# A change to a kernel

A Trainium2 kernel in raw Bass. Each change is traced through the code before it is run; then its result is given, and at the end why.

## The inputs

From the reference program:

~~~python
D_MODEL = 1024
BATCH = 1
SEQ = 512
DEPTH = 2
DEC_BATCH = 1
DEC_SEQ = 64
PAST_LEN = 256
CHUNK = 64
Q_BLOCK = 128
N_EVEN = (DEPTH + 1) // 2
N_ODD = DEPTH // 2
DEEP_ALPHA = (2.0 * DEPTH) ** 0.25
DEEP_BETA = (8.0 * DEPTH) ** -0.25
EPS = 1e-6
D_FF = 2816
GDN_H = 4
GDN_DK = 128
GDN_DV = 128
GDN_CONV = 4
GDN_QKV = GDN_H * (2 * GDN_DK + GDN_DV)
MLA_H = 4
MLA_NOPE = 128
MLA_ROPE = 64
MLA_V = 128
MLA_Q_LORA = 256
MLA_KV_LORA = 128
MLA_SCALE = (MLA_NOPE + MLA_ROPE) ** -0.5
ROPE_THETA = 10000.0
OFF_Z = GDN_QKV
OFF_B = OFF_Z + GDN_H * GDN_DV
OFF_A = OFF_B + GDN_H
OFF_QA = OFF_A + GDN_H
OFF_KVA = OFF_QA + MLA_Q_LORA
IN_COLS = OFF_KVA + MLA_KV_LORA + MLA_ROPE
MIX_OUT = GDN_H * GDN_DV + MLA_H * MLA_V
S5_M = 16
S5_G = D_MODEL // S5_M
S5_P = 64
kernel_name = 'hybrid_streaming_gdn_mla_s5'
~~~

The reference program's inputs, by name, type and shape:

~~~text
x_prompt: float32 [1, 512, 1024]
x_sample: float32 [1, 64, 1024]
c_prompt: float32 [1, 1024]
c_sample: float32 [1, 1024]
cache_mla_latent: float32 [1, 1, 256, 128]
cache_mla_krope: float32 [1, 1, 256, 64]
state_gdn: float32 [1, 1, 4, 128, 128]
state_gdn_conv: float32 [1, 1, 3, 1536]
state_s5_re: float32 [1, 1, 64, 64]
state_s5_im: float32 [1, 1, 64, 64]
w_ada: float32 [2, 1024, 9216]
b_ada: float32 [2, 9216]
ln_g: float32 [2, 3, 1024]
ln_b: float32 [2, 3, 1024]
w_ff_in: float32 [2, 2, 1024, 5632]
w_ff_out: float32 [2, 2, 2816, 1024]
w_mix_in: float32 [1, 1024, 2504]
gdn_conv_w: float32 [1, 4, 1536]
gdn_a_log: float32 [1, 4]
gdn_dt_bias: float32 [1, 4]
gdn_norm_w: float32 [1, 128]
mla_q_norm: float32 [1, 256]
mla_w_q_b: float32 [1, 256, 768]
mla_kv_norm: float32 [1, 128]
mla_w_kv_b: float32 [1, 128, 1024]
w_mix_out: float32 [1, 1024, 1024]
s5_lambda_re: float32 [1, 64, 64]
s5_lambda_im: float32 [1, 64, 64]
s5_log_dt: float32 [1, 64]
s5_b_re: float32 [1, 64, 64, 16]
s5_b_im: float32 [1, 64, 64, 16]
s5_c_re: float32 [1, 64, 16, 64]
s5_c_im: float32 [1, 64, 16, 64]
s5_d: float32 [1, 1024]
s5_w_glu: float32 [1, 1024, 1024]
s5_w_out: float32 [1, 1024, 1024]
~~~

## The kernel

This version passes the check below. Parts that the changes do not touch are left out, as marked.

~~~python
from contextlib import ExitStack
import numpy as np
import concourse.bass as bass
from concourse import mybir
F32 = mybir.dt.float32
F32R = mybir.dt.float32r
ALU = mybir.AluOpType
ACT = mybir.ActivationFunctionType
AX = mybir.AxisListType
P = 128
D = 1024
KD = D // P
SEQ, DEC = 512, 64
TOKENS = SEQ + DEC
# ... lines 15 to 17 left out
HS = 12
ALPHA = (2.0 * 2) ** 0.25
EPS = 1e-6
BLOCK = 2048
# ... lines 22 to 32 left out
SUB = 8
NC = TOKENS // SUB
NCP = SEQ // SUB
# ... lines 36 to 67 left out
class Chain:
    def __init__(self, eng, sem):
        self.eng, self.sem, self.n = eng, sem, 0
    def step(self, ins):
        self.n += 1
        ins.then_inc(self.sem, 1)
        self.eng.wait_ge(self.sem, self.n)
def trunk(nc, i, o):
    stack = ExitStack()
    sem = lambda name: stack.enter_context(nc.semaphore(name))
# ... lines 78 to 80 left out
    W0 = A0 + 2 * HS * TOKENS * 4
    E0 = W0 + 6 * BLOCK * 4
    TOP = 229344
    class Region:
        def __init__(self, at, end):
            self.at, self.end = at, end
        def __call__(self, name, shape, dt=F32):
# ... lines 88 to 90 left out
            t = nc.alloc_sbuf_tensor_at(name, shape, dt, offset=self.at)
# ... lines 92 to 97 left out
    ra = Region(A0, W0)
    h_hi, h_lo = (ra(n, [P, HS, TOKENS], F32R) for n in ("h_hi", "h_lo"))
    rw = Region(W0, E0)
    w_raw = rw("w_raw", [P, NS, BLOCK])
    w_lo = nc.alloc_sbuf_tensor_at("w_lo", [P, NS, BLOCK], F32R, offset=W0)
    w_hi = rw("w_hi", [P, NS, BLOCK], F32R)
    re = Region(E0, TOP)
    ident = re("ident", [P, P])
# ... lines 106 to 121 left out
    uf = nc.alloc_sbuf_tensor_at("uf", [P, KD, TOKENS], F32, offset=A0)
    u_f32 = nc.alloc_sbuf_tensor_at("u_f32", [P, KD, TOKENS], F32, offset=U0 + KD * TOKENS * 4)
    def ln_scratch(n, at):
        hi = A0 + at * TOKENS * 4
        lo = hi + HS * TOKENS * 4
        return (nc.alloc_sbuf_tensor_at(f"sq{n}", [P, SQ, HALF], F32, offset=hi),
                nc.alloc_sbuf_tensor_at(f"ln_std{n}", [P, 2, HALF], F32, offset=lo),
                nc.alloc_sbuf_tensor_at(f"ln_rstd{n}", [P, 2, HALF], F32, offset=lo + TOKENS * 4))
    ln_tail = ln_scratch("_tail", SEGS[1][1])
    ln_front = (nc.alloc_sbuf_tensor_at("sq_front", [P, SQ, HALF], F32, offset=A0),
                nc.alloc_sbuf_tensor_at("ln_std_front", [P, 2, HALF], F32, offset=A0 + 2 * TOKENS * 4),
                nc.alloc_sbuf_tensor_at("ln_rstd_front", [P, 2, HALF], F32, offset=A0 + 3 * TOKENS * 4))
    def ln_tiles(n):
        return ln_front if n == 4 else ln_tail
    ada_w0 = nc.alloc_sbuf_tensor_at("ada_w0", [P, KD, KD, P], F32, offset=U0)
    ada_w1 = nc.alloc_sbuf_tensor_at("ada_w1", [P, KD, D], F32, offset=A0)
    ps = nc.alloc_psum_tensor("ps", [P, 8, 512], F32)
# ... lines 139 to 183 left out
    for name, count in STREAM:
        w_ = (SEGS[int(name[-1])][1] * P if name[:3] == "out" else KD * P if name in ("mix_out", "s5_out") else BLOCK)
# ... lines 186 to 192 left out
    def split_hi(act, g):
# ... lines 194 to 196 left out
        act.activation(w_hi[:, g % NS, 0:WIDTH[g]], w_raw[:, g % NS, 0:WIDTH[g]], ACT.Copy).then_inc(s_whi, 1)
# ... lines 198 to 410 left out
    def u_full(n):
        return uf if n == 4 else u_f32
    def u_scalar(act, n, a):
# ... lines 414 to 417 left out
        for k in range(KD):
# ... lines 419 to 422 left out
            if n != 4:
                wait_modulated(act, n, a, k)
                act.activation(half(u_hi, k, a), half(u_f32, k, a), ACT.Copy).then_inc(s_uhi, 1)
# ... lines 426 to 430 left out
    def wait_modulated(eng, n, a=1, k=KD - 1):
        eng.wait_ge(s_uf, ln_count(n, a, k))
        if a:
            eng.wait_ge(s_us, KD * n + k + 1)
# ... lines 435 to 571 left out
    ra = Region(A0, W0)
# ... lines 573 to 580 left out
    rows_b = Region(RM0, W0)
# ... lines 582 to 592 left out
    sqm = nc.alloc_sbuf_tensor_at("sqm", [P, 2, TOKENS], F32, offset=E1 + QT * TOKENS * 4)
    t2 = nc.alloc_sbuf_tensor_at("t2", [P, TOKENS], F32, offset=T2)
    t3 = nc.alloc_sbuf_tensor_at("t3", [P, TOKENS], F32, offset=T2 + TOKENS * 4)
    og = nc.alloc_sbuf_tensor_at("og", [P, HEADS, TOKENS], F32, offset=E1)
# ... lines 597 to 605 left out
    sets = [[ru2(n, [P, HEADS, P]) for n in names],
            [nc.alloc_sbuf_tensor_at(n + "2", [P, HEADS, P], F32, offset=at) for n, at in zip(names, places)]]
    assert RM0 + 2 * BYTES <= W0 and 2 * BYTES <= 2 * PADW * 4 and BYTES <= TOKENS * 4
    st = nc.alloc_sbuf_tensor_at("st", [P, 2, HEADS, P], F32, offset=KP0)
    uu = nc.alloc_sbuf_tensor_at("uu", [P, 2, HEADS, P], F32, offset=KP0 + 4096)
    rn = nc.alloc_sbuf_tensor_at("rn", [P, TOKENS], F32, offset=KP0 + 4096)
    rstd = nc.alloc_sbuf_tensor_at("rstd", [P, TOKENS], F32, offset=KP0 + 4096 + 2304)
# ... lines 613 to 623 left out
    ra3 = Region(A0 + QT * PADW * 4, W0)
# ... lines 625 to 682 left out
    def mix_in_scalar(act):
        def evacuate(r, m_, dst_p0, dst_p1, dst_s):
            src = pair(2 * r + m_)
            act.activation(dst_p0, src[:, 0:1, :], ACT.Copy)
            act.activation(dst_p1, src[:, 1:2, 0:SEQ - HALF], ACT.Copy)
            return act.activation(dst_s, src[:, 1:2, SEQ - HALF:HALF], ACT.Copy)
# ... lines 689 to 706 left out
        for b in range(4):
            split_hi(act, g_in + 8 + b)
            act.wait_ge(s_blk, g_in + 7 + b)
            for m_ in range(2):
                last = act.activation(halves(dest[2 * b + m_]), pair(2 * (b % 2) + m_), ACT.Copy)
            last.then_inc(s_evac, 1)
    def mix_in_vector(dve):
# ... lines 714 to 717 left out
        W = PADW - 3
        for b in range(6):
            split_lo(dve, g_in + b + 2)
            dve.wait_ge(s_evac, g_in + b + 1)
            for m_ in range(2):
# ... lines 723 to 725 left out
                for a in range(CONV):
                    wcol = cols[:, C_CONV + 4 * t + a:C_CONV + 4 * t + a + 1]
                    if a:
                        dve.wait_ge(s_conv, 4 * t + a)
                        ins = dve.scalar_tensor_tensor(out=ctmp[:, m_, 0:W], in0=xp[:, t, a:a + W],
                                                       scalar=wcol, in1=ctmp[:, m_, 0:W],
                                                       op0=ALU.mult, op1=ALU.add)
                    else:
                        ins = dve.tensor_scalar(ctmp[:, m_, 0:W], xp[:, t, 0:W], wcol, None, ALU.mult)
                    ins.then_inc(s_conv, 1)
# ... lines 736 to 740 left out
    def norms_scalar(act):
        act.wait_ge(s_qkv, QT)
        act.wait_ge(s_evac, g_in + 10)
        step = lambda ins, n_: (ins.then_inc(s_ga, 1), act.wait_ge(s_ga, n_))
# ... lines 745 to 758 left out
        step(act.activation(rows[32:36, :], gcum[0:4, :], ACT.Copy), 7)
# ... lines 760 to 764 left out
    def norms_vector(dve):
# ... lines 766 to 789 left out
        for j in range(10):
            dve.wait_ge(s_rb, j + 1)
            spread = pair(1 + j % 3)
            if j < 8:
                ins = dve.tensor_tensor(halves(qkv[:, j, :]), halves(qkv[:, j, :]), spread, ALU.mult)
            elif j == 8:
                for m_ in range(2):
                    ins = dve.scalar_tensor_tensor(out=halves(qa[:, m_, :]), in0=halves(qa[:, m_, :]),
                                                   scalar=cols[:, C_QN + m_:C_QN + m_ + 1], in1=spread,
                                                   op0=ALU.mult, op1=ALU.mult)
            else:
                ins = dve.scalar_tensor_tensor(out=halves(ckv[:, 0:TOKENS]), in0=halves(kvraw[:, :]),
                                               scalar=cols[:, C_KVN:C_KVN + 1], in1=spread,
                                               op0=ALU.mult, op1=ALU.mult)
            ins.then_inc(s_ru, 1)
# ... lines 805 to 809 left out
    def norms_tensor(pe):
# ... lines 811 to 819 left out
        for j in range(10):
            if j >= 3:
                pe.wait_ge(s_ru, j - 2)
            for a in range(2):
                m = pe.matmul(pair(1 + j % 3)[:, a, :], ident[0:10, j:j + 1].broadcast_to([10, P]),
# ... lines 825 to 828 left out
        for b, t0, n_ in BLK:
            m = pe.transpose(ps[0:n_, b // 4, (b % 4) * P:(b % 4) * P + P], rows[:, t0:t0 + n_], ident[:, :])
# ... lines 831 to 840 left out
    def gdn_tensor(pe):
        def gram(b, t0, n_):
# ... lines 843 to 850 left out
            for h in range(HEADS):
                m = pe.matmul(bank(0, P, n_)[:, h, :], ident[0:4, h:h + 1].broadcast_to([4, P]),
# ... lines 853 to 860 left out
            for i_, f in ((3, k), (4, v)):
                for h in range(HEADS):
                    m = pe.transpose(bank(i_, n_)[:, h, :], f(h), ident[:, :])
                m.then_inc(s_g1[w], 1)
        def first_product(b, n_, lv):
# ... lines 866 to 870 left out
            for h in range(HEADS):
                m = pe.matmul(bank(level_banks(w)[0], n_, n_)[:, h, :], cm[0:n_, h, 0:n_],
                              zi[0:n_, h, 0:n_] if lv else ident[0:n_, 0:n_], start=True, stop=True)
# ... lines 874 to 912 left out
    def gdn_scalar(act):
        for blocks in PAIRS_OF_BLOCKS:
# ... lines 915 to 925 left out
            for lv in range(1, LEVELS):
                for b, t0, n_ in blocks:
# ... lines 928 to 931 left out
                    act.activation(sets[w][5][0:n_, :, 0:n_], bank(level_banks(w)[0], n_, n_),
                                   ACT.Copy).then_inc(s_ys[w], 1)
            for b, t0, n_ in blocks:
                w, j = b % 2, b // 2
                act.wait_ge(s_uw[w], j + 1)
                act.activation(uv[0:n_, 4 * b:4 * b + 4, :], bank(3, n_), ACT.Copy)
                act.activation(wt[:, 4 * b:4 * b + 4, 0:n_], bank(4, P, n_), ACT.Copy).then_inc(s_bd[w], 1)
    def gdn_vector(dve):
        link = chains["dve"].step
        mask = lambda m_, n_: masks[0:n_, m_:m_ + 1, 0:n_].broadcast_to([n_, HEADS, n_])
        def scaled(b, t0, n_):
            w, j = b % 2, b // 2
            kp, vp, dl, xi, zi, ys, cm = sets[w]
            col = lambda kind, h: ctok[0:n_, b, 32 * kind + h:32 * kind + h + 1]
# ... lines 946 to 951 left out
            for h in range(HEADS):
                ins = dve.tensor_scalar(pt[0:n_, 4 * b + h, 0:n_], bank(0, n_, n_)[:, h, :], col(1, h), 0.0,
                                        ALU.subtract, ALU.min)
            ins.then_inc(s_dx[w], 1)
# ... lines 956 to 960 left out
            for h in range(HEADS):
                dve.tensor_scalar(kp[0:n_, h, :], bank(3, n_)[:, h, :], col(2, h), None, ALU.mult)
                dve.tensor_scalar(kd[0:n_, 4 * b + h, :], bank(3, n_)[:, h, :], col(3, h), None, ALU.mult)
                ins = dve.tensor_scalar(vp[0:n_, h, :], bank(4, n_)[:, h, :], col(0, h), None, ALU.mult)
            ins.then_inc(s_kv[w], 1)
            dve.wait_ge(s_de[w], 2 * j + 2)
            for h in range(HEADS):
                ins = dve.scalar_tensor_tensor(out=dl[0:n_, h, 0:n_], in0=bank(1, n_, n_)[:, h, :], scalar=col(0, h),
                                               in1=dl[0:n_, h, 0:n_], op0=ALU.mult, op1=ALU.mult)
            link(ins)
# ... lines 971 to 976 left out
        def start(b, n_):
# ... lines 978 to 980 left out
            one = ident[0:n_, 0:n_].rearrange("p (a c) -> p a c", a=1).broadcast_to([n_, HEADS, n_])
# ... lines 982 to 1040 left out
    def scan_vector(dve):
        all_blocks_done(dve)
        dve.memset(st[:, 0, :, :], 0.0).then_inc(s_st, 1)
        for c in range(9):
# ... lines 1045 to 1053 left out
            for h in range(HEADS):
                ins = dve.scalar_tensor_tensor(out=st[:, s, h, :], in0=st[:, s, h, :], scalar=ge[:, h, c:c + 1],
                                               in1=bank(4 + c % 2)[:, h, :], op0=ALU.mult, op1=ALU.add)
            ins.then_inc(s_st, 1)
# ... lines 1058 to 1064 left out
    def scan_scalar(act):
        act.activation(zg[:, :, :], zg[:, :, :], ACT.Silu).then_inc(s_zs, 1)
        for c in range(9):
# ... lines 1068 to 1070 left out
            act.activation(og[:, :, c * CH:c * CH + CH],
                           ps[:, 2 + c % 2, 0:HEADS * CH].rearrange("p (h t) -> p h t", h=HEADS),
                           ACT.Copy).then_inc(s_oc, 1)
    def onorm_scalar(act):
# ... lines 1075 to 1082 left out
        for h in range(HEADS):
# ... lines 1084 to 1086 left out
            act.activation(u_hi[:, h, :], og[:, h, :], ACT.Copy).then_inc(s_oh, 1)
    def onorm_tensor(pe):
# ... lines 1089 to 1096 left out
        for h in range(HEADS):
            if h == 3:
                pe.wait_ge(s_ru, 11)
            for a in range(2):
                m = pe.matmul(pair(1 + h % 3)[:, a, :], ident[0:4, h:h + 1].broadcast_to([4, P]),
# ... lines 1102 to 1149 left out
    def mla_tensor(pe):
# ... lines 1151 to 1181 left out
        for n in range(NU + 2):
# ... lines 1183 to 1202 left out
            if 1 <= n <= NU:
# ... lines 1204 to 1208 left out
                for t in range(-(-nk // P)):
                    w = min(P, nk - t * P)
                    mm = pe.transpose(ps[0:w, 2 + u % 2, t * P:t * P + nq], pp[0:nq, u % 2, t * P:t * P + w],
                                      ident[0:nq, 0:nq])
                mm.then_inc(s_tp, 1)
    def mla_scalar(act):
# ... lines 1215 to 1217 left out
        for m_ in range(2):
            act.activation(cq_hi[:, m_, :], qa[:, m_, :], ACT.Copy).then_inc(s_ch, 1)
        act.activation(ck_hi[:, :], ckv[:, :], ACT.Copy).then_inc(s_ch, 1)
        for m_ in range(6):
            act.wait_ge(s_mp if m_ < 5 else s_blk, m_ + 1 if m_ < 5 else g_mla + 1)
            dst = qn[:, m_, :] if m_ < 4 else qr[:, m_ - 4, :]
            act.activation(halves(dst), pair(m_ % 4), ACT.Copy).then_inc(s_me if m_ < 5 else s_evac, 1)
        split_hi(act, g_mla + 2)
        for h in range(HEADS):
            act.wait_ge(s_mp, 6 + h)
            act.activation(kn[:, h, :].rearrange("p (a t) -> p a t", a=2), ps[:, 2 * h:2 * h + 2, 0:KPAD // 2],
                           ACT.Copy).then_inc(s_me, 1)
        act.wait_ge(s_ol, 4)
        for t in range(7):
            act.wait_ge(s_mp if t < 6 else s_blk, 10 + t if t < 6 else g_mla + 2)
            act.activation(vt[:, t, :], ps[:, t, :], ACT.Copy).then_inc(s_me if t < 6 else s_evac, 1)
        split_hi(act, g_mla + 3)
        for n in range(NU + 2):
# ... lines 1236 to 1242 left out
            if 1 <= n <= NU:
# ... lines 1244 to 1250 left out
                ins = act.activation(ppt[:, u % 2, 0:full, 0:nq], src[:, 0:full, 0:nq], ACT.Copy)
                if nk % P:
                    ins = act.activation(ppt[0:nk % P, u % 2, full, 0:nq], src[0:nk % P, full, 0:nq], ACT.Copy)
                ins.then_inc(s_pc, 1)
            if n >= 2 and n % 4 == 1:
# ... lines 1256 to 1258 left out
                act.activation(u_hi[:, 4:8, q0:q0 + nq],
                               ps[:, 4 + gi % 2, 0:HEADS * nq].rearrange("p (h t) -> p h t", h=HEADS),
                               ACT.Copy).then_inc(s_oh, 1)
# ... lines 1262 to 1264 left out
            dve.wait_ge(s_ch, m_ + 1)
            dve.tensor_tensor(cq_lo[:, m_, :], qa[:, m_, :], cq_hi[:, m_, :].bitcast(F32),
                              ALU.subtract).then_inc(s_cl, 1)
        dve.wait_ge(s_ch, 3)
        dve.tensor_tensor(ck_lo[:, :], ckv[:, :], ck_hi[:, :].bitcast(F32), ALU.subtract).then_inc(s_cl, 1)
        split_lo(dve, g_mla + 2)
        split_lo(dve, g_mla + 3)
        dve.wait_ge(s_rope, 32)
        for j in range(2):
            dve.wait_ge(s_rp, j + 1)
            link(dve.tensor_tensor(halves(rtmp[:, :]), pair(j), halves(rope[:, 1, :]), ALU.mult))
            link(dve.tensor_tensor(qr[:, j, :], qr[:, j, :], rope[:, 0, :], ALU.mult))
            dve.tensor_tensor(qr[:, j, :], qr[:, j, :], rtmp[:, :], ALU.add).then_inc(s_kr, 1)
            dve.wait_ge(s_kr, j + 1)
        dve.wait_ge(s_rp, 4)
        link(dve.tensor_tensor(halves(kr[:, 0:TOKENS]), pair(2), halves(rope[:, 0, :]), ALU.mult))
        link(dve.tensor_tensor(halves(rtmp[:, :]), pair(3), halves(rope[:, 1, :]), ALU.mult))
        dve.tensor_tensor(kr[:, 0:TOKENS], kr[:, 0:TOKENS], rtmp[:, :], ALU.add).then_inc(s_kr, 1)
        for n in range(NU + 2):
            if n < NU:
                h, q0, nq, k0, nk = UNITS[n]
                dve.wait_ge(s_sc, n + 1)
                if q0 < SEQ:
                    link(dve.memset(ps[0:CH, n % 2, nk - CH:nk], -1e30))
                link(dve.tensor_reduce(sm[0:nq, 0, n:n + 1], ps[0:nq, n % 2, 0:nk], AX.X, ALU.max))
                dve.tensor_scalar(sm[0:nq, 1, n:n + 1], sm[0:nq, 0, n:n + 1], -MLA_SCALE, None,
                                  ALU.mult).then_inc(s_mx, 1)
            if 1 <= n <= NU:
                u = n - 1
                h, q0, nq, k0, nk = UNITS[u]
                dve.wait_ge(s_sx, u + 1)
                link(dve.reciprocal(sm[0:nq, 3, u:u + 1], sm[0:nq, 2, u:u + 1]))
                dve.tensor_scalar(pp[0:nq, u % 2, 0:nk], pp[0:nq, u % 2, 0:nk], sm[0:nq, 3, u:u + 1], None,
                                  ALU.mult).then_inc(s_pn, 1)
            if n >= 2 and n % 4 == 1:
                h, q0, nq, k0, nk = UNITS[n - 2]
                gi = (n - 2) // 4
                dve.wait_ge(s_oh, 4 + gi + 1)
                dve.tensor_tensor(u_lo[:, 4:8, q0:q0 + nq],
                                  ps[:, 4 + gi % 2, 0:HEADS * nq].rearrange("p (h t) -> p h t", h=HEADS),
                                  u_hi[:, 4:8, q0:q0 + nq].bitcast(F32), ALU.subtract).then_inc(s_ol, 1)
    def mix_tensor(pe):
        head(pe, "mix_in", 1)
        for b in range(2, 10):
            product(pe, "mix_in", b, 2, KD, u_hi, u_lo)
        norms_tensor(pe)
        gdn_tensor(pe)
        scan_tensor(pe)
        onorm_tensor(pe)
        mla_tensor(pe)
        pe.wait_ge(s_ol, 9)
        out_tensor(pe, "mix_out", 1, KD, u_hi, u_lo)
    def out_scalar(act, name, n):
        for b in range(KD - 2):
            split_hi(act, first[name] + b + 2)
            if n == 1 and b == 2:
                conditioning_scalar(act, s_in2, True)
        ln_scalar(act, name, n)
    def mix_scalar(act):
        act.wait_ge(s_ada_t, 4 * UNITS0)
        mix_in_scalar(act)
        norms_scalar(act)
        gdn_scalar(act)
        scan_scalar(act)
        onorm_scalar(act)
        mla_scalar(act)
        out_scalar(act, "mix_out", 1)
    def mix_vector(dve):
        dve.wait_ge(s_ada_t, 4 * UNITS0)
        mix_in_vector(dve)
        norms_vector(dve)
        gdn_vector(dve)
        scan_vector(dve)
        onorm_vector(dve)
        mla_vector(dve)
        gate_vector(dve, 1)
        out_vector(dve, "mix_out", 1)
        dve.wait_ge(s_out, 96)
    rp = Region(U0, A0)
    rot = rp("rot", [P, 2, PAIRS, NC])
# ... lines 1345 to 1351 stand in the diff
    rq = Region(A0 + HS * TOKENS * 4, SQ0 + HS * TOKENS * 4)
    eb = rq("eb", [P, 2, 2, 4, P])
    tz = [rq(f"tz{n}", [P, 8, P]) for n in range(2)]
    ta, tb = (rq(n, [P, 4, NC]) for n in ("ta", "tb"))
    rl = Region(SQ0 + HS * TOKENS * 4, W0)
    bz, zz = (rl(n, [P, 2, 4, NC]) for n in ("bz", "zz"))
    rs = Region(E1, E1 + 4 * TOKENS * 4)
    be = rs("be", [P, 2, 2, 4, P])
    rz = Region(E1 + 4 * TOKENS * 4, TOP)
    par = rz("par", [P, 5, PAIRS])
    sc = rz("sc", [P, 9, PAIRS])
    ah = rz("ah", [P, 2, PAIRS])
    steps = rz("steps", [P, 17 + NC])
    d_skip = rz("d_skip", [P, KD])
    d_diag = rz("d_diag", [P, KD, 16])
    bb = rz("bb", [P, 2, PAIRS, 16])
    MAT = 2 * 4 * (SUB + 1) * 16 * 4
    WM1 = rz.at
    pw = rz("pw", [P, 2, PAIRS, SUB + 1])
    c_par = rz("c_par", [P, 2, PAIRS, 16])
    pa, pb = (rz(n, [P, 4 * 9 * 16]) for n in ("pa", "pb"))
    WM0 = rz.at
    wm_new = rz("wm_new", [P, 2, 4, SUB + 1, 16])
    WM2 = rz.at
    rz.at += MAT
    be_new = nc.alloc_sbuf_tensor_at("be_new", [P, 2, 4, P], F32, offset=WM2)
    wm = [nc.alloc_sbuf_tensor_at(f"wm{n}", [P, 2, 4, SUB + 1, 16], F32, offset=at) for n, at in enumerate((WM0, WM1, WM2))]
    xx = rz("xx", [P, 2, 2, 4, NC + 1])
    fin = rz("fin", [P, 2, 2, PAIRS])
    LAG0 = (SUB - 1) * 16
    hst = rz("hst", [P, LAG0 + P])
# ... lines 1383 to 1388 stand in the diff
    s_par = sem("s5_parameters_loaded")
    s_pa = sem("s5_parameter_scalar")
    s_pv5 = sem("s5_parameter_vector")
    s_be = sem("s5_end_matrix_ready")
    s_bs = sem("s5_end_matrix_stored")
    s_bl = [sem(f"s5_end_matrix_loaded_{n}") for n in range(2)]
    s_ws = sem("s5_output_matrix_stored")
# ... lines 1396 to 1407 stand in the diff
    s_hc = sem("s5_lags_copied")
    s_hs = sem("s5_lags_stored")
    s_tz = [sem(f"s5_frame_matrix_loaded_{n}") for n in range(2)]
    s_yo = sem("s5_frame_output_ready")
    s_x5 = sem("s5_states_ready")
    s_t4 = sem("s5_state_output_ready")
    s_y3 = sem("s5_state_output_copied")
    s_y5 = sem("s5_output_ready")
    s_yg = sem("s5_gelu_ready")
    s_yh = sem("s5_gelu_hi_ready")
    s_yl = sem("s5_gelu_parts_ready")
    s_gs = sem("glu_sigmoid_ready")
    s_gh = sem("glu_hi_ready")
    s_gl = sem("glu_ready")
    s_s5v = sem("s5_vector_step")
    def s5_sync(sp):
        sp.wait_ge(s_bs, 16 * KD)
        for n in range(2):
            end_matrix_load(sp, n)
        sp.wait_ge(s_ws, 16 * KD)
        for n in range(3):
            output_matrix_load(sp, n)
        glu = lambda b: i["w_glu"][b, :, :]
# ... lines 1431 to 1437 stand in the diff
                    if n >= 3:
                        sp.wait_ge(s_t4, n - 2)
                        output_matrix_load(sp, n)
                    frame_matrix_load(sp, n)
                sp.wait_ge(s_y5, KD)
            g = g0 + b
            sp.wait_ge(s_blk, g - NS + 1)
            sp.dma_start(w_raw[:, g % NS, 0:WIDTH[g]], glu(b)).then_inc(s_raw[g % NS], 16)
        stream_load(sp, "s5_out", lambda b: i["w_s5_out"][b, :, :])
    def end_matrix_load(sp, n):
# ... lines 1448 to 1453 stand in the diff
        sp.wait_ge(s_hs, 16 * (n + 1))
        if n >= 2:
            sp.wait_ge(s_yo, n - 1)
        for j in range(SUB):
            sp.dma_start(tz[n % 2][16 * j:16 * j + 16, :, :],
                         lag_rows[n, :, 16 * j:16 * j + P].rearrange("(g c) x -> c g x", g=8)).then_inc(s_tz[n % 2], 16)
    C1 = 6.28125
    C2 = float(2 * np.pi - C1)
    BIG = 12582912.0
    CLIP = 3.1415925
    def turns(eng, link, a, r):
        link(eng.tensor_scalar(r, a, float(1 / (2 * np.pi)), BIG, ALU.mult, ALU.add))
        link(eng.tensor_scalar(r, r, BIG, None, ALU.subtract))
    def without_turns(eng, link, a, r):
        link(eng.scalar_tensor_tensor(out=a, in0=r, scalar=-C1, in1=a, op0=ALU.mult, op1=ALU.add))
        link(eng.scalar_tensor_tensor(out=a, in0=r, scalar=-C2, in1=a, op0=ALU.mult, op1=ALU.add))
        link(eng.tensor_scalar(a, a, -CLIP, CLIP, ALU.max, ALU.min))
    def one(v):
        return v.rearrange("p (q j) -> p q j", j=1)
    def power_row(a, w):
        return steps[:, a:a + w].rearrange("p (q j) -> p q j", q=1).broadcast_to([P, PAIRS, w])
    def s5_gpsimd(pool):
        pool.wait_ge(s_ada_t, 4 * ADA_UNITS)
        for dst, src in ((par[:, :, :], i["s5_par"]), (steps[:, :], i["steps"]), (b_par[:, :, :, :], i["s5_b"]),
                         (c_par[:, :, :, :], i["s5_c"]), (d_skip[:, :], i["s5_d"])):
            pool.dma_start(dst, src).then_inc(s_par, 16)
        for n in range(KD):
            pool.wait_ge(s_be, n + 1)
            pool.dma_start(end_matrices[n, :, :, :, :], be_new[:, :, :, :]).then_inc(s_bs, 16)
            pool.wait_ge(s_w5, n + 1)
            pool.dma_start(output_matrices[n, :, :, :, :, :], wm_new[:, :, :, :, :]).then_inc(s_ws, 16)
        pool.wait_ge(s_x5, KD)
        for n, k in enumerate(("s5_p", "s5_s")):
            pool.dma_start(o[k], fin[:, n, :, :]).then_inc(s_out, 16)
    def s5_parameter_stages_vector(dve):
        link = chains["s5"].step
        lr, li = par[:, 0, :], par[:, 1, :]
        theta = par[:, 2, :]
        dt, lrdt, th, k1, cr, ci, den, t0, radius = (sc[:, n, :] for n in range(9))
        tt = lambda out, a, b, op: dve.tensor_tensor(out, a, b, op)
        W = SUB + 1
        p3 = lambda t, w: t[:, 0:PAIRS * w].rearrange("p (q j) -> p q j", j=w)
        def one_frame():
            dve.wait_ge(s_ada_t, 4 * ADA_UNITS)
            dve.wait_ge(s_par, 16 * 5)
            dve.wait_ge(s_pa, 1)
            link(dve.tensor_scalar(lr, lr, -1e-4, None, ALU.min))
            link(tt(lrdt, lr, dt, ALU.mult))
            link(tt(th, li, dt, ALU.mult))
            turns(dve, link, th, t0)
            without_turns(dve, link, th, t0)
            link(tt(p3(ang, W), one(th).broadcast_to([P, PAIRS, W]), power_row(0, W), ALU.mult))
            link(tt(pw[:, 0, :, :], one(lrdt).broadcast_to([P, PAIRS, W]), power_row(0, W), ALU.mult))
            turns(dve, link, ang[:, :], rnd[:, :])
            without_turns(dve, link, ang[:, :], rnd[:, :])
            dve.tensor_copy(theta, p3(ang, W)[:, :, SUB]).then_inc(s_pv5, 1)
        def powers():
            dve.wait_ge(s_pa, 4)
            dve.wait_ge(s_pv5, 1)
            link(tt(pw[:, 1, :, :], pw[:, 1, :, :], pw[:, 0, :, :], ALU.mult))
            link(dve.tensor_copy(radius, pw[:, 0, :, SUB]))
            link(tt(pw[:, 0, :, :], pw[:, 0, :, :], p3(rnd, W), ALU.mult))
        def input_matrix():
            ar, ai = pw[:, 0, :, 1], pw[:, 1, :, 1]
            link(tt(den, lr, lr, ALU.mult))
            link(tt(k1, li, li, ALU.mult))
            link(tt(den, den, k1, ALU.add))
            link(dve.reciprocal(den, den))
            link(dve.tensor_scalar(t0, ar, -1.0, None, ALU.add))
            link(tt(cr, t0, lr, ALU.mult))
            link(tt(k1, ai, li, ALU.mult))
            link(tt(cr, cr, k1, ALU.add))
            link(tt(cr, cr, den, ALU.mult))
            link(tt(ci, ai, lr, ALU.mult))
            link(tt(k1, t0, li, ALU.mult))
            link(tt(ci, ci, k1, ALU.subtract))
            link(tt(ci, ci, den, ALU.mult))
            crb, cib = (one(v).broadcast_to([P, PAIRS, 16]) for v in (cr, ci))
            tq, tr = (t[:, 0:PAIRS * 16].rearrange("p (q c) -> p q c", c=16) for t in (pa, pb))
            tt(bb[:, 0, :, :], b_par[:, 0, :, :], crb, ALU.mult)
# ... lines 1534 to 1538 left out
        def last_states():
            ar, ai, h_re, h_im = pw[:, 0, :, SUB], pw[:, 1, :, SUB], par[:, 3, :], par[:, 4, :]
# ... lines 1541 to 1548 left out
            link(dve.tensor_reduce(sc[:, 3, 0:16], ident[:, :].rearrange("p (g m) -> p m g", g=8), AX.X, ALU.add))
# ... lines 1550 to 1565 left out
        def end_matrix(n):
            if n:
                dve.wait_ge(s_bs, 16 * n)
            outer(n, SUB, bb, ALU.subtract, ALU.add,
                  [be_new[:, z, :, :].rearrange("p q (j c) -> p q j c", c=16) for z in range(2)], s_be)
        def output_matrix(n):
            if n:
                dve.wait_ge(s_ws, 16 * n)
            outer(n, SUB + 1, c_par, ALU.add, ALU.subtract, [wm_new[:, z, :, :, :] for z in range(2)], s_w5)
        def turning_angles():
            dve.memset(bp[:, :, :, :], 0.0).then_inc(s_pv5, 1)
            link(tt(rot[:, 1, :, :], one(theta).broadcast_to([P, PAIRS, NC]), power_row(17, NC), ALU.mult))
# ... lines 1578 to 1582 left out
        def decay():
            link(dve.tensor_copy(rho[:, :, :], one(radius).broadcast_to([P, PAIRS, NC])))
# ... lines 1585 to 1593 left out
    def s5_parameter_stages_scalar(act):
        step = lambda ins, n_: (ins.then_inc(s_pa, 1), act.wait_ge(s_pa, n_))
# ... lines 1596 to 1599 left out
        def powers():
            act.wait_ge(s_pv5, 1)
            a3 = ang[:, :].rearrange("p (q j) -> p q j", j=SUB + 1)
            r3 = rnd[:, :].rearrange("p (q j) -> p q j", j=SUB + 1)
# ... lines 1604 to 1607 left out
        def input_pairs():
            act.wait_ge(s_pv5, 2)
            for z in range(2):
                for h in range(2):
                    rows_ = slice(64 * h, 64 * h + 64)
                    act.activation(bp[rows_, z, :, 16 * h:16 * h + 16], bb[rows_, z, :, :], ACT.Copy).then_inc(s_bp, 1)
# ... lines 1614 to 1617 left out
            step(act.activation(rot[:, 0, :, :], rot[:, 0, :, :], ACT.Sin, scale=-1.0,
                                bias=cols[:, C_HPI:C_HPI + 1]), 6)
        return {"out20": {1: time_step, 2: powers}, "out21": {1: input_pairs, 5: frame}}
    def s5_vector(dve):
        link = chains["s5"].step
        tt = lambda out, a, b, op: dve.tensor_tensor(out, a, b, op)
        def states(n):
            r, q = n % 2, slice(4 * n, 4 * n + 4)
            co, si = rot[:, 0, q, :], rot[:, 1, q, :]
            e_re, e_im = (ps[:, 2 + z, 0:4 * NC].rearrange("p (q c) -> p q c", q=4) for z in range(2))
            dve.wait_ge(s_e5, n + 1)
            tt(bz[:, 0, :, :], e_re, co, ALU.mult)
            tt(ta[:, :, :], e_im, si, ALU.mult)
            tt(bz[:, 1, :, :], e_im, co, ALU.mult)
            tt(tb[:, :, :], e_re, si, ALU.mult).then_inc(s_ei, 1)
            dve.wait_ge(s_ei, n + 1)
            tt(bz[:, 0, :, :], bz[:, 0, :, :], ta[:, :, :], ALU.add)
            link(tt(bz[:, 1, :, :], bz[:, 1, :, :], tb[:, :, :], ALU.subtract))
            link(tt(bz[:, :, :, NCP], bz[:, :, :, NCP], ah[:, :, q], ALU.add))
            for z in range(2):
                ins = dve.tensor_tensor_scan(zz[:, z, :, :].rearrange("p q c -> p (q c)"),
                                             rho[:, q, :].rearrange("p q c -> p (q c)"),
                                             bz[:, z, :, :].rearrange("p q c -> p (q c)"), 0.0, ALU.mult, ALU.add)
            link(ins)
            if n >= 2:
                dve.wait_ge(s_t4, n - 1)
            x_re, x_im = (xx[:, r, z, :, 1:NC + 1] for z in range(2))
            tt(x_re, zz[:, 0, :, :], co, ALU.mult)
            tt(ta[:, :, :], zz[:, 1, :, :], si, ALU.mult)
            tt(x_im, zz[:, 1, :, :], co, ALU.mult)
            link(tt(tb[:, :, :], zz[:, 0, :, :], si, ALU.mult))
            tt(x_re, x_re, ta[:, :, :], ALU.subtract)
            link(tt(x_im, x_im, tb[:, :, :], ALU.add))
            dve.tensor_copy(fin[:, 0, :, q], xx[:, r, :, :, NCP])
            link(dve.tensor_copy(fin[:, 1, :, q], xx[:, r, :, :, NC]))
            dve.tensor_copy(xx[:, r, :, :, NCP], par[:, 3:5, q]).then_inc(s_x5, 1)
            dve.wait_ge(s_x5, n + 1)
        def low(k):
            dve.wait_ge(s_yh, k + 1)
            tt(u_lo[:, k, :], uf[:, k, :], u_hi[:, k, :].bitcast(F32), ALU.subtract).then_inc(s_yl, 1)
        link(dve.memset(xx[:, :, :, :, 0:1], 0.0))
        dve.wait_ge(s_pa, 6)
        for n in range(KD):
            states(n)
        dve.wait_ge(s_h5, KD)
        for k in range(KD):
            low(k)
        g0 = first["glu"]
        for b in range(4):
            for m_ in range(2):
                k = 2 * b + m_
                dve.wait_ge(s_gs, k + 1)
                if m_ == 1:
                    dve.nop().then_inc(s_evac, 1)
                link(tt(hf[:, m_, :], sg[:, m_, :], uf[:, k, :], ALU.mult))
                dve.tensor_copy(glu_hi(k), hf[:, m_, :]).then_inc(s_gh, 1)
                dve.wait_ge(s_gh, k + 1)
                tt(h_lo[:, k, :], hf[:, m_, :], glu_hi(k).bitcast(F32), ALU.subtract).then_inc(s_gl, 1)
            dve.wait_ge(s_gl, 2 * b + 2)
            split_lo(dve, g0 + b + 2)
        gate_vector(dve, 4)
        out_vector(dve, "s5_out", 4)
        dve.wait_ge(s_out, 16 * STORES)
    def glu_hi(k):
        return h_hi[:, 8 + k, :] if k < 4 else h_lo[:, 4 + k, :]
    def s5_scalar(act):
        def gelu(u):
            act.wait_ge(s_y5, u + 1)
            act.activation(uf[:, u, :].rearrange("p (c a s) -> p a s c", a=2, s=SUB // 2),
                           ps[:, 6:8, 0:4 * NC].rearrange("p a (s c) -> p a s c", s=SUB // 2),
                           ACT.Gelu_apprx_tanh).then_inc(s_yg, 1)
        def high(k):
            act.wait_ge(s_yg, k + 1)
            act.activation(u_hi[:, k, :], uf[:, k, :], ACT.Copy).then_inc(s_yh, 1)
        def end_matrix_copy(n):
            act.wait_ge(s_et, n + 1)
            if n >= 2:
                act.wait_ge(s_e5, n - 1)
            act.activation(eb[:, n % 2, :, :, :].rearrange("p z q c -> p z (q c)"), ps[:, 2:4, :],
                           ACT.Copy).then_inc(s_eb, 1)
# ... lines 1698 to 1719 stand in the diff
                act.wait_ge(s_y5, u - 1)
            for a in range(2):
                ins = act.activation(
# ... lines 1723 to 1738 stand in the diff
                gelu(n - 1)
            if n + 2 < KD:
                frames_copy(n + 2)
        act.wait_ge(s_x5, KD)
        for k in range(3):
            high(k)
        output_copy(KD - 1)
        for k in range(3, KD - 1):
            high(k)
        gelu(KD - 1)
        high(KD - 1)
        g0 = first["glu"]
        for b in range(4):
            act.wait_ge(s_blk, g0 + b + 1)
            for m_ in range(2):
                if b >= 1:
                    act.wait_ge(s_gl, 2 * b + m_ - 1)
                ins = act.activation(halves(sg[:, m_, :]), pair(2 * (b % 2) + m_), ACT.Sigmoid)
                ins.then_inc(s_gs, 1)
            act.wait_ge(s_gs, 2 * b + 2)
            split_hi(act, g0 + b + 2)
        out_scalar(act, "s5_out", 4)
    def s5_tensor(pe):
        def end_matrix_turn(n):
            pe.wait_ge(s_bl[n % 2], 16 * (n // 2 + 1))
            if n >= 1:
                pe.wait_ge(s_ei, n)
            for z in range(2):
                for q in range(4):
                    m = pe.transpose(ps[:, 2 + z, q * P:q * P + P], be[:, n % 2, z, q, :], ident[:, :])
# ... lines 1769 to 1774 stand in the diff
                pe.matmul(out, bp[:, 0, 4 * n + q, :], powers_of[0], start=True, stop=False)
# ... lines 1776 to 1798 stand in the diff
                    q, h = g // 2, g % 2
                    m = pe.matmul(ps[64 * h:64 * h + 64, 2 + z, q * NC:q * NC + NC],
                                  eb[:, r, z, q, 64 * h:64 * h + 64], u2[:, r, g, :], start=True, stop=True)
            m.then_inc(s_e5, 1)
        def frame_output(n):
            r = n % 2
            pe.wait_ge(s_tz[r], 16 * SUB * (n // 2 + 1))
            if n >= 1:
                pe.wait_ge(s_y3, n)
            for g in range(8):
                m = pe.matmul(ps[0:NC, 4 + g % 2, (g // 2) * P:(g // 2) * P + P], u2[:, r, g, :], tz[r][:, g, :],
                              start=g < 2, stop=False)
            m.then_inc(s_yo, 1)
        def state_output(u):
            r = u % 2
            pe.wait_ge(s_x5, u + 1)
            for q in range(4):
                for z in range(2):
                    for h in range(2):
                        rows_ = slice(64 * h, 64 * h + 64)
                        m = pe.matmul(ps[0:NC, 4 + h, q * P:q * P + P], xx[rows_, r, z, q, 0:NC],
                                      wm[u % 3][rows_, z, q, 1:SUB + 1, :].rearrange("p j c -> p (j c)"),
                                      start=False, stop=q == 3 and z == 1)
            m.then_inc(s_t4, 1)
        def output_turn(u):
            pe.wait_ge(s_y3, u + 1)
            if u >= 1:
                pe.wait_ge(s_yg, u)
            for s in range(SUB):
                m = pe.transpose(ps[:, 6 + s // 4, (s % 4) * NC:(s % 4) * NC + NC], y3[0:NC, u % 2, s, :],
                                 ident[0:NC, 0:NC])
# ... lines 1830 to 1853 stand in the diff
        for b in range(1, 4):
            product(pe, "glu", b, 2, KD, u_hi, u_lo)
        pe.wait_ge(s_gl, KD)
        out_tensor(pe, "s5_out", 4, KD, glu_hi, lambda k: h_lo[:, k, :])
    constant_loads = [(ident[:, :], i["ident"]), (mean_w[:, :], i["mean_w"]), (masks[:, :, :], i["masks"]),
                      (swap[:, :, :], i["swap"]), (onecol[:, :], i["onecol"]), (b_ada[:, :, :], i["b_ada"]),
                      (ln_g[:, :, :], i["ln_g"]), (ln_b[:, :, :], i["ln_b"]), (cols[:, :], i["cols"])]
    chains = {}
    block = stack.enter_context(nc.Block())
    @block.sync
    def _(sp):
        ada_sync(sp)
        ffn_sync(sp, 0)
        mix_sync(sp)
        ffn_sync(sp, 1)
        ffn_sync(sp, 2)
        s5_sync(sp)
        ffn_sync(sp, 3)
    @block.gpsimd
    def _(pool):
        ada_load(pool, 0, UNITS0, 0)
        u_gpsimd(pool, 0)
        ada_load(pool, 0, UNITS0, 1)
        u_gpsimd(pool, 1)
        mix_gpsimd(pool)
        pool.wait_ge(s_ol, 9)
        pool.dma_start(c_act[:, :, :], i["c"]).then_inc(s_in2, 16)
        ada_load(pool, UNITS0, ADA_IN[2, 0], 0)
        u_gpsimd(pool, 2)
        ada_load(pool, UNITS0, ADA_IN[2, 0], 1)
        ada_load(pool, ADA_IN[2, 0], ADA_UNITS, 0)
        u_gpsimd(pool, 3)
        ada_load(pool, ADA_IN[2, 0], ADA_UNITS, 1)
        s5_gpsimd(pool)
        u_gpsimd(pool, 5)
        for a in range(2):
            for k in range(KD):
                pool.wait_ge(s_x, KD * (NMOD - 1) + KD * a + k + 1)
                pool.dma_start(half(o["y"], k, a), half(x, k, a)).then_inc(s_out, 16)
        pool.wait_ge(s_out, 16 * (2 * KD + STORES))
    @block.scalar
    def _(act):
        chains["act"] = Chain(act, s_act)
        act.dma_start(x[:, :, :], i["x"]).then_inc(s_cst, 16)
        for dst, src in constant_loads:
            act.dma_start(dst, src).then_inc(s_cst, 16)
        conditioning_scalar(act, s_in, False)
        for b in range(2):
            split_hi(act, b)
        for a in range(2):
            u_scalar(act, 0, a)
        ffn_scalar(act, 0)
        mix_scalar(act)
        ffn_scalar(act, 1)
        ffn_scalar(act, 2)
        s5_scalar(act)
        ffn_scalar(act, 3)
    @block.vector
    def _(dve):
        chains["dve"] = Chain(dve, s_dve)
        chains["s5"] = Chain(dve, s_s5v)
        ada_vector_first(dve)
        scale_vector(dve, 0)
        for b in range(2):
            split_lo(dve, b)
        for k in range(KD):
            u_sample(dve, 0, k)
        ffn_vector(dve, 0)
        mix_vector(dve)
        dve.wait_ge(s_ada_c, 2)
        ffn_vector(dve, 1)
        ffn_vector(dve, 2)
        s5_vector(dve)
        ffn_vector(dve, 3)
    @block.tensor
    def _(pe):
        ada_tensor_first(pe)
        ffn_tensor(pe, 0)
        mix_tensor(pe)
        ffn_tensor(pe, 1)
# ... lines 1934 to 1989 left out
def shape_constants():
# ... lines 1991 to 2013 left out
    steps = np.tile(np.concatenate([arange(9), arange(7, -1, -1), arange(NCP), arange(DEC // SUB)]).astype(float32),
                    (P, 1))
    return {"steps": steps, "ident": eye(P, dtype=float32), "mean_w": np.full((P, P), 1.0 / D, float32), "masks": masks,
            "swap": swap, "onecol": onecol, "rope": rope, "blockdiag": bd.reshape(P, P)}
def kernel(**inputs):
# ... lines 2019 to 2039 left out
    a["w_in"] = np.ascontiguousarray(w.reshape(4, FT, P, BLOCK))
# ... lines 2041 to 2045 left out
    aps = {k: nc.dram_tensor(f"in_{k}", v.shape, mybir.dt.from_np(v.dtype), kind="ExternalInput").ap()
           for k, v in a.items()}
    outs = {k: nc.dram_tensor(f"out_{k}", s, F32, kind="ExternalOutput").ap() for k, s in OUTS.items()}
# ... lines 2049 to 2052 left out
~~~

## The check

Each version is built for the chip and then run in the instruction-level simulator with its race detector on. The run must end, and the outputs must be finite and agree with the reference within bounds. A version can fail by a data race, a semaphore race, a deadlock, NaN or inf, wrong values, a read of memory that it has not written, or a refusal by the build. The simulator fills memory that was never written with NaN and refuses most reads of bytes that still belong to an earlier tile.

## Change 1, to the kernel above

~~~diff
--- before.py
+++ after.py
@@ -1345,7 +1345,7 @@
     rho = rp("rho", [P, PAIRS, NC])
     bp = rp("bp", [P, 2, PAIRS, 32])
     S_SLOT = (first["glu"] + 2) % NS
-    u3 = nc.alloc_sbuf_tensor_at("u3", [P, 2, 8, P], F32, offset=W0 + S_SLOT * BLOCK * 4)
+    us = nc.alloc_sbuf_tensor_at("us", [P, 2, SUB, NC], F32, offset=W0 + S_SLOT * BLOCK * 4)
     y3 = nc.alloc_sbuf_tensor_at("y3", [P, 2, SUB, P], F32, offset=W0 + (NS + S_SLOT) * BLOCK * 4)
     SQ0 = A0 + SEGS[1][1] * TOKENS * 4
     u2 = Region(A0 + KD * TOKENS * 4, SQ0)("u2", [P, 2, 8, NC])
@@ -1383,6 +1383,7 @@
     b_par = nc.alloc_sbuf_tensor_at("b_par", [P, 2, PAIRS, 16], F32, offset=WM0)
     ang = nc.alloc_sbuf_tensor_at("ang", [P, PAIRS * (SUB + 1)], F32, offset=WM2)
     rnd = nc.alloc_sbuf_tensor_at("rnd", [P, PAIRS * (SUB + 1)], F32, offset=WM2 + 1152)
+    frame_rows = nc.dram_tensor("frame_rows", [KD, P, SUB, NC], F32, kind="Internal").ap()
     lag_rows = nc.dram_tensor("lag_rows", [KD, P, LAG0 + P], F32, kind="Internal").ap()
     end_matrices = nc.dram_tensor("end_matrices", [KD, P, 2, 4, P], F32, kind="Internal").ap()
     output_matrices = nc.dram_tensor("output_matrices", [KD, P, 2, 4, SUB + 1, 16], F32, kind="Internal").ap()
@@ -1396,12 +1397,11 @@
     s_wl = [sem(f"s5_output_matrix_loaded_{n}") for n in range(3)]
     s_bp = sem("s5_input_pairs_ready")
     s_w5 = sem("s5_output_matrix_ready")
-    s_t3 = sem("s5_frames_turned")
     s_u3 = sem("s5_frames_copied")
+    s_fs = sem("s5_frames_stored")
     s_et = sem("s5_end_matrix_turned")
     s_eb = sem("s5_end_matrix_copied")
-    s_t2 = sem("s5_frames_regrouped")
-    s_u2 = sem("s5_frames_regrouped_copied")
+    s_u2 = [sem(f"s5_frames_loaded_{n}") for n in range(2)]
     s_e5 = sem("s5_end_input_ready")
     s_ei = sem("s5_end_input_read")
     s_h5 = sem("s5_lags_ready")
@@ -1431,7 +1431,10 @@
         g0 = first["glu"]
         for b in range(4):
             if b == 2:
+                frames_load(sp, 0)
                 for n in range(KD):
+                    if n + 1 < KD:
+                        frames_load(sp, n + 1)
                     if n >= 2:
                         sp.wait_ge(s_et, n - 1)
                         end_matrix_load(sp, n)
@@ -1448,6 +1451,15 @@
         sp.dma_start(be[:, n % 2, :, :, :], end_matrices[n, :, :, :, :]).then_inc(s_bl[n % 2], 16)
     def output_matrix_load(sp, n):
         sp.dma_start(wm[n % 3][:, :, :, :, :], output_matrices[n, :, :, :, :, :]).then_inc(s_wl[n % 3], 16)
+    def frames_load(sp, n):
+        sp.wait_ge(s_u3, n + 1)
+        sp.dma_start(frame_rows[n, :, :, :], us[:, n % 2, :, :]).then_inc(s_fs, 16)
+        sp.wait_ge(s_fs, 16 * (n + 1))
+        if n >= 2:
+            sp.wait_ge(s_yo, n - 1)
+        for j in range(SUB):
+            sp.dma_start(u2[16 * j:16 * j + 16, n % 2, :, :],
+                         frame_rows[n, :, SUB - 1 - j, :].rearrange("(g c) x -> c g x", g=8)).then_inc(s_u2[n % 2], 16)
     def frame_matrix_load(sp, n):
         sp.wait_ge(s_hc, n + 1)
         sp.dma_start(lag_rows[n, :, :], hst[:, :]).then_inc(s_hs, 16)
@@ -1698,22 +1710,14 @@
         def lag_copy(n):
             if n:
                 act.wait_ge(s_hs, 16 * n)
+            act.wait_ge(s_h5, n + 1)
             act.activation(hst[:, LAG0:LAG0 + P], ps[:, 0, 4 * NC:4 * NC + P], ACT.Copy).then_inc(s_hc, 1)
         def frames_copy(n):
-            act.wait_ge(s_t3, n + 1)
+            wait_modulated(act, 4, 1, n)
             if n >= 2:
-                act.wait_ge(s_t2, n - 1)
-            for a in range(2):
-                ins = act.activation(u3[0:NC, n % 2, :, 64 * a:64 * a + 64].rearrange("p g (s m) -> p g s m", m=16),
-                                     ps[0:NC, a, :].rearrange("p (s g m) -> p g s m", s=4, g=8), ACT.Copy)
-            ins.then_inc(s_u3, 1)
-        def regrouped_copy(n):
-            act.wait_ge(s_t2, n + 1)
-            act.wait_ge(s_h5, n + 1)
-            if n >= 2:
-                act.wait_ge(s_yo, n - 1)
-            act.activation(u2[:, n % 2, :, :].rearrange("p (a g) c -> p a (g c)", a=2), ps[:, 0:2, 0:4 * NC],
-                           ACT.Copy).then_inc(s_u2, 1)
+                act.wait_ge(s_fs, 16 * (n - 1))
+            act.activation(us[:, n % 2, :, :], uf[:, n, :].rearrange("p (c s) -> p s c", s=SUB),
+                           ACT.Copy).then_inc(s_u3, 1)
         def output_copy(u):
             act.wait_ge(s_t4, u + 1)
             if u >= 2:
@@ -1723,16 +1727,14 @@
                     y3[0:NC, u % 2, :, :].rearrange("p t (q a m) -> p t q a m", a=2, m=16)[:, :, :, a, :],
                     ps[0:NC, 4 + a, :].rearrange("p (q t m) -> p t q m", q=4, t=SUB), ACT.Copy)
             ins.then_inc(s_y3, 1)
+        frames_copy(0)
         end_matrix_copy(0)
-        frames_copy(0)
-        regrouped_copy(0)
         lag_copy(0)
         frames_copy(1)
         for n in range(KD):
             if n >= 1:
                 output_copy(n - 1)
             if n + 1 < KD:
-                regrouped_copy(n + 1)
                 lag_copy(n + 1)
                 end_matrix_copy(n + 1)
             if n >= 1:
@@ -1769,6 +1771,8 @@
             m.then_inc(s_et, 1)
         def lags(n):
             pe.wait_ge(s_wl[n % 3], 16 * (n // 3 + 1))
+            if n:
+                pe.wait_ge(s_hc, n)
             for q in range(4):
                 out = ps[32 * q:32 * q + 32, 0, 4 * NC:4 * NC + P]
                 powers_of = [wm[n % 3][:, z, q, 0:SUB, :].rearrange("p j c -> p (j c)") for z in range(2)]
@@ -1776,23 +1780,9 @@
                 pe.matmul(out[:, 0:16], ident[:, 32 * q:32 * q + 32], d_diag[:, n, :], start=False, stop=False)
                 m = pe.matmul(out, bp[:, 1, 4 * n + q, :], powers_of[1], start=False, stop=True)
             m.then_inc(s_h5, 1)
-        def frames_turn(n):
-            wait_modulated(pe, 4, 1, n)
-            if n >= 1:
-                pe.wait_ge(s_hc, n)
-            for j in range(SUB):
-                m = pe.transpose(ps[0:NC, j // 4, (j % 4) * P:(j % 4) * P + P],
-                                 uf[:, n, :].rearrange("p (c s) -> p s c", s=SUB)[:, SUB - 1 - j, :], ident[:, :])
-            m.then_inc(s_t3, 1)
-        def regroup(n):
-            pe.wait_ge(s_u3, n + 1)
-            for g in range(8):
-                m = pe.transpose(ps[:, g // 4, (g % 4) * NC:(g % 4) * NC + NC], u3[0:NC, n % 2, g, :],
-                                 ident[0:NC, 0:NC])
-            m.then_inc(s_t2, 1)
         def end_inputs(n):
             r = n % 2
-            pe.wait_ge(s_u2, n + 1)
+            pe.wait_ge(s_u2[r], 16 * SUB * (n // 2 + 1))
             pe.wait_ge(s_eb, n + 1)
             for z in range(2):
                 for g in range(8):
@@ -1830,24 +1820,18 @@
             m.then_inc(s_y5, 1)
         pe.wait_ge(s_evac, first["glu"])
         end_matrix_turn(0)
-        frames_turn(0)
         pe.wait_ge(s_bp, 4)
-        regroup(0)
         lags(0)
-        frames_turn(1)
         for n in range(KD):
             end_inputs(n)
             if n >= 1:
                 state_output(n - 1)
             if n + 1 < KD:
-                regroup(n + 1)
                 lags(n + 1)
                 end_matrix_turn(n + 1)
             if n >= 1:
                 output_turn(n - 1)
             frame_output(n)
-            if n + 2 < KD:
-                frames_turn(n + 2)
         state_output(KD - 1)
         output_turn(KD - 1)
         product(pe, "glu", 0, 2, KD, u_hi, u_lo, lambda k: pe.wait_ge(s_yl, k + 1))
~~~

### Trace

1. The diff in order.
- `u3` gives way to `us` `[P, 2, SUB, NC]`, at the same offset in the weight slot `S_SLOT`.
- `frame_rows`, `[KD, P, SUB, NC]`, is added in DRAM.
- `s_t3` and `s_t2` go, `s_fs` arrives, and `s_u2` becomes a pair.
- The sync engine gets `frames_load(sp, 0)` before its loop and `frames_load(sp, n + 1)` at the top of each trip, ahead of `end_matrix_load(sp, n)`.
- `frames_load` stores `us` to DRAM and then loads `u2` by eight DMAs.
- `lag_copy` takes over the `s_h5` wait. `frames_copy` now copies from `uf`, and `regrouped_copy` is dropped.
- The scalar engine's opening order becomes frames 0, end matrix 0, lag 0, frames 1.
- On the tensor engine `lags` gains a wait on `s_hc`, `frames_turn` and `regroup` go, and `end_inputs` waits on `s_u2[r]`.

2. Is `us` sound in size and place? It takes 2 × 8 × 72 × 4 = 4608 bytes of a slot of 2048 × 4 = 8192. Block `first["glu"] + 2` is the slot's next owner. Its load follows `sp.wait_ge(s_y5, KD)` on the sync queue, so it comes after every frame. The previous owner, block g0 - 1, feeds the last output product, and `wait_modulated(act, 4, 1, n)` waits on values normalised from that product. The layer norm lines are left out, so the semaphore chain itself cannot be quoted.

3. Is the regrouping the same mapping? Formerly `frames_turn` put time `SUB - 1 - j` of channel 16g + m at bank row c, and `regroup` turned that into `u2[16j + m, g, c]`. Now `us[p, s, c]` = uf[p, n, 8c + s], and the load takes `frame_rows[n, :, SUB - 1 - j, :]` through `"(g c) x -> c g x"` with g = 8. That gives u2[16j + m, g, x] = uf[16g + m, n, 8x + 7 - j]. For j = 0 both place step 7 in partitions 0 to 15. Shapes are [16, 8, 72] on both sides, partitions come from dim 0, and the last dim is contiguous. The values agree.

4. Are the new counts right? Store n adds 16 to `s_fs`, and `sp.wait_ge(s_fs, 16 * (n + 1))` precedes both the reload and the next store, so only one store is in flight at a time. This meets the DMA page of the Trainium skill, which says that a DMA reading what an earlier DMA wrote must wait for the full completion count. `frames_copy(2)` waits for 16, meaning store 0 has finished reading `us[:, 0]`. Each load adds 8 × 16 = 128 to its parity's `s_u2`, and `end_inputs` waits for `16 * SUB * (n // 2 + 1)`: 128 for n = 0 and 1, 256 for n = 2. Load 2 waits for `s_yo` ≥ 1, which `frame_output(0)` posts after the last read of slot 0. These close.

5. Is bank 0 still ordered for `lags`? Columns 288 to 415 are written. `lags(1)` waits for `s_hc` ≥ 1, posted when `lag_copy(0)` has read. `lag_copy(n)` waits for `s_h5` ≥ n + 1. Within the loop this closes. For `lags(0)` the old `regroup(0)` wait on `s_u3` tied it to the modulated activations; now only `s_evac`, `s_bp` and `s_wl[0]` stand ahead. Whether the layer norm statistics of the previous stage are still being read from bank 0 depends on left-out lines. This stays open and unproven.

6. Now progress. The sync engine's queue, as written: initial `end_matrix_load` 0 and 1, output matrices 0 to 2, glu blocks 0 and 1, then at b == 2 `frames_load(0)` and the loop.

First trip, n = 0: `frames_load(1)` needs `s_u3` ≥ 2. The scalar engine reaches `frames_copy(1)` after `end_matrix_copy(0)` (`s_et` ≥ 1, met by `end_matrix_turn(0)` on the initial load) and `lag_copy(0)` (`s_h5` ≥ 1). `frame_matrix_load(0)` then needs `s_hc` ≥ 1. It goes through.

7. Trip n = 1 on the sync engine: `frames_load(2)` needs `s_u3` ≥ 3, from `frames_copy(2)`, the last item of the scalar loop's trip 0. Ahead of it stand `lag_copy(1)` (`s_hs` ≥ 16 and `s_h5` ≥ 2) and `end_matrix_copy(1)` (`s_et` ≥ 2). The tensor engine's trip 0 runs `end_inputs(0)`, `lags(1)` and `end_matrix_turn(1)`, the last needing `s_bl[1]` ≥ 16, which the initial load supplies. `frame_output(0)` then posts `s_yo` = 1. Trip 1 goes through, `frame_matrix_load(1)` included.

8. Trip n = 2 on the sync engine. Its first item is `frames_load(sp, 3)`, whose first line is `sp.wait_ge(s_u3, n + 1)`, so `s_u3` ≥ 4. Only afterwards come `sp.wait_ge(s_et, 1)` and `end_matrix_load(sp, 2)`. Who posts the fourth `s_u3`?

`frames_copy(3)` does, at the end of the scalar loop's trip 1. Before it in that trip are `output_copy(0)`, `lag_copy(2)`, `end_matrix_copy(2)` and `gelu(0)`. `end_matrix_copy(2)` begins with `act.wait_ge(s_et, n + 1)`, so `s_et` ≥ 3. That increment is posted by `end_matrix_turn(2)` in the tensor engine's trip 1, whose first line is `pe.wait_ge(s_bl[n % 2], 16 * (n // 2 + 1))`: `s_bl[0]` ≥ 32.

9. Can `s_bl[0]` reach 32 in any other way? The printed increment is in `end_matrix_load`, on `s_bl[n % 2]`. Matrix 0 gave 16 before the loop, and matrix 1 went to `s_bl[1]`. The next on parity 0 is matrix 2, on the sync queue behind the blocked `frames_load(3)`. The cycle is therefore: sync waits for `frames_copy(3)`, the scalar engine waits for `end_matrix_turn(2)`, and the tensor engine waits for `end_matrix_load(2)` behind that same sync wait. All three wait in program order on their own queues, so timing cannot help.

Was it avoided earlier? In the old loop trip 2 of the sync engine opened with `sp.wait_ge(s_et, 1)` and `end_matrix_load(2)`, with nothing on `s_u3` ahead, so `s_bl[0]` reached 32.

10. The remaining places. The `frames_copy` operands are SBUF to SBUF on the scalar engine with three dims, which is legal. `frame_rows` is wholly written per n before it is read. No remaining printed line waits on the removed `s_t3` or `s_t2`.

11. Weighing. The cycle of step 8 is certain on every schedule once the third trip is reached. The bank 0 question of step 5 comes earlier but is only possible, resting on unseen lines. The forecast is that the run stops with the sync, scalar and tensor engines waiting on one another.

Verdict before the run: it deadlocks (chance of passing: 3 in 100).

### Result

The version deadlocked.

~~~text
DeadlockException: Deadlock detected!
simulate(): machine quiescent with 14 timeline(s) still parked — deadlock:
  Core 0: PE waits for SP, SP waits for ACT, ACT waits for PE.
  The program has branches, so an instruction said to be still to come may never run.
  Core 0: PE is stuck at I-19808 (EventSemaphore, just before kernel.py:1770): s5_end_matrix_loaded_0 (Sem210) is 16 and must be >= 32. SP I-535 (DMACopy, kernel.py:1451) would add 16, but comes 10 instructions after I-523, where SP is stuck; 2 more instructions would add
~~~

## Trying a fix

Steps 8 and 9 found it: PE at line 1770 has `s5_end_matrix_loaded_0` 16 against 32, and SP I-535, line 1451, stands behind I-523. The message is cut after "would add". `end_matrix_load(n)` must precede `frames_load(n + 1)`; step 5's lost ordering is restored too.

~~~diff
--- before.py
+++ after.py
@@ -1434,6 +1434,4 @@
                 frames_load(sp, 0)
                 for n in range(KD):
-                    if n + 1 < KD:
-                        frames_load(sp, n + 1)
                     if n >= 2:
                         sp.wait_ge(s_et, n - 1)
@@ -1442,4 +1440,6 @@
                         sp.wait_ge(s_t4, n - 2)
                         output_matrix_load(sp, n)
+                    if n + 1 < KD:
+                        frames_load(sp, n + 1)
                     frame_matrix_load(sp, n)
                 sp.wait_ge(s_y5, KD)
@@ -1822,4 +1822,5 @@
         end_matrix_turn(0)
         pe.wait_ge(s_bp, 4)
+        wait_modulated(pe, 4, 1, 0)
         lags(0)
         for n in range(KD):
~~~

Matrix n, and `output_matrix_load(n)` from n = 3 on, now precede the wait for `frames_copy(n + 1)`. That copy further needs lag store n - 1, issued a trip earlier, and `s_yo` ≥ n comes from `frame_output(n - 1)`, so the cycle opens. The modulation wait for channel block 0 restores the order of `lags(0)` against bank 0's likely earlier readers. Counts are unchanged; a hidden race over left-out users of `u2` or the weight slot is the remaining risk, judged small. Chance of passing: 87 in 100.

The patched version passed the check.

The run confirms that `frames_load` below both matrix loads opens the cycle and cures the fault; the patched version was not run on a chip. `wait_modulated(pe, 4, 1, 0)` adds more order than this fault needs. It gives up the chance for `lags(0)` to run ahead of that modulation. Its ground, "bank 0's likely earlier readers", is a guess at left-out lines, and no run tested that hunk alone.

## Why change 1 failed

A queue that waits in program order must not wait for a result that needs a transfer still behind that wait. The rule comes from the order of the code's waits on the sync queue. Before the change, that loop had no `s_u3` wait ahead of the matrix loads.

A chip would hang too: the code's waits are unsatisfiable, the DMA page has the issuing sequencer wait before dispatch, and the debugging page lists unsatisfiable semaphore waits as a cause of hangs. Not run there.

The trace in hindsight. The forecast before the first run was right. Steps 8 and 9 decided it and hold. Steps 6 and 7 recount correctly: trips 0 and 1 pass because the two initial loads cover matrices 0 and 1.

One detail of step 5 is incomplete: `s_evac`, `s_bp` and `s_wl[0]` are not the only waits ahead of `lags(0)`, since `end_matrix_turn(0)` before it also waits for `s_bl[0]`. That does not touch the cycle.

Step 2 left the layer norm semaphore chain to unseen lines, and the patched version leaves it as it was. Step 5 left bank 0 before `lags(0)` open. The patched version puts a modulation wait there, so its pass does not show whether the bank was in danger without that wait. The simulator found no race in the patched version; that settles nothing about the chip.

To carry over. When a wait is put into a queue that runs in program order, check that nothing queued behind it is needed to produce the result it waits for. Where buffers are loaded ahead of a loop, trace at least through the first trip that they no longer cover.
